# A change to a kernel

A Trainium2 kernel in raw Bass. Each change is traced through the code before it is run; then its result is given, and at the end why.

## The inputs

From the reference program:

~~~python
D_MODEL = 1024
BATCH = 1
SEQ = 256
DEPTH = 2
D_MIX = D_MODEL
DIFF_WIDTH = D_MIX // 2
DSA_WIDTH = D_MIX - DIFF_WIDTH
DIFF_HEADS = 4
DIFF_V_DIM = DIFF_WIDTH // DIFF_HEADS
DIFF_QK_DIM = DIFF_V_DIM // 2
DSA_HEADS = 4
DSA_HEAD_DIM = DSA_WIDTH // DSA_HEADS
IDX_HEADS = 8
IDX_DIM = 64
INDEX_TOPK = 256
ROPE_THETA = 500000.0
ROPE_FRACTION = 4
Q_BLOCK = 128
NORM_EPS = 1e-6
SUBLN_EPS = 1e-5
LN_EPS = 1e-6
SPLIT_SIZES = (
    DIFF_WIDTH, DIFF_WIDTH, DIFF_WIDTH, DIFF_WIDTH,
    DSA_WIDTH, DSA_WIDTH, DSA_WIDTH, DSA_WIDTH,
    IDX_HEADS * IDX_DIM, IDX_DIM, IDX_HEADS,
)
N_IN = sum(SPLIT_SIZES)
SPLIT_OFFSETS = [int(o) for o in np.cumsum(SPLIT_SIZES)[:-1]]
kernel_name = 'hybrid_diffattn_dsa_parallel_heads'
_drawn_inputs = setup_inputs
def setup_inputs(seed: int = 0) -> dict:
    key = jax.random.key(seed)
    ks = jax.random.split(key, 14)
    nrm = jax.random.normal
    f32 = jnp.float32
    return {
        'x': nrm(ks[0], (BATCH, SEQ, D_MODEL), f32),
        'positions': jnp.arange(SEQ, dtype=jnp.int32),
        'pre_norm_w': 1.0 + 0.02 * nrm(ks[1], (DEPTH, D_MODEL), f32),
        'post_norm_w': 1.0 + 0.02 * nrm(ks[2], (DEPTH, D_MODEL), f32),
        'w_in': nrm(ks[3], (DEPTH, D_MODEL, N_IN), f32) * D_MODEL ** -0.5,
        'w_out': nrm(ks[4], (DEPTH, D_MIX, D_MODEL), f32) * D_MIX ** -0.5,
        'lambda_q1': 0.1 * nrm(ks[5], (DEPTH, DIFF_QK_DIM), f32),
        'lambda_k1': 0.1 * nrm(ks[6], (DEPTH, DIFF_QK_DIM), f32),
        'lambda_q2': 0.1 * nrm(ks[7], (DEPTH, DIFF_QK_DIM), f32),
        'lambda_k2': 0.1 * nrm(ks[8], (DEPTH, DIFF_QK_DIM), f32),
        'diff_subln_w': 1.0 + 0.02 * nrm(ks[9], (DEPTH, DIFF_V_DIM), f32),
        'idx_k_norm_w': 1.0 + 0.02 * nrm(ks[10], (DEPTH, IDX_DIM), f32),
        'idx_k_norm_b': 0.02 * nrm(ks[11], (DEPTH, IDX_DIM), f32),
    }
def setup_inputs(seed=0):
    import zlib
    import numpy as np
    out = dict(_drawn_inputs(seed))
    spreads = {}
    factors = {}
    for name, (base, spread) in spreads.items():
        noise = np.random.default_rng([zlib.crc32(name.encode()), seed]).standard_normal(out[name].shape)
        drawn = base * np.exp(spread * noise) if base else spread * noise
        out[name] = __import__('jax').numpy.asarray(drawn.astype(out[name].dtype))
    for name, factor in factors.items():
        out[name] = (out[name] * factor).astype(out[name].dtype)
    return out
~~~

## The kernel

This version passes the check below. Parts that the changes do not touch are left out, as marked.

~~~python
from contextlib import ExitStack
import numpy as np
import concourse.bass as bass
from concourse import mybir
F32 = mybir.dt.float32
F32R = mybir.dt.float32r
I32 = mybir.dt.int32
ALU = mybir.AluOpType
ACT = mybir.ActivationFunctionType
AX = mybir.AxisListType
P = 128
DEPTH = 2
SEQ = 256
D_MODEL = 1024
WIDTH = 512
HEADS = 4
E = WIDTH // HEADS
# ... lines 18 to 25 left out
BLOCKS = SEQ // P
# ... lines 27 to 38 left out
IQ, MIXED, DG, SG, DQ, DK, SQ, SK, DV, SV = range(10)
PARTS = (8, 9, 3, 7, 0, 1, 4, 5, 2, 6)
TAIL_N = IDX_DIM + IDX_HEADS
CUT = (TAIL_N + WIDTH) // 2
# ... lines 43 to 52 left out
    return ([(0, 0), (0, 1), (1, 0), (1, 1)] if layer == 0 else [(0, 0), (1, 0), (0, 1), (1, 1)]) + REST
def place(layer, chunk, b):
    return order(layer).index((chunk, b))
HD = DIFF_QK // ROPE_FRACTION // 2
HS = E // ROPE_FRACTION // 2
NF = HD + HS
PRE_N = FREQ_AT + NF
XT_N = PRE_N + KT * SEQ
ROW = dict(lq1=DIFF_QK, lk1=DIFF_QK, lq2=DIFF_QK, lk2=DIFF_QK, ik_w=IDX_DIM, ik_b=IDX_DIM,
           post=D_MODEL, lam_init=1, one_minus=1)
AT = {}
# ... lines 64 to 73 stand in the diff
S_USES = 15
SCORES_IN_O = (2, 3, 8, 9)
SCORES_IN_S = tuple(j for j in range(S_USES) if j not in SCORES_IN_O)
class Count:
    def __init__(self, sem, per_layer, before=0):
        self.sem, self.per_layer, self.before = sem, per_layer, before
    def at(self, layer, n):
        return layer * self.per_layer + (self.before + n)
def build_trunk(nc, x, x_t, rows, w_in, w_out, scratch, out):
    ctx = ExitStack()
    with ctx:
# ... lines 85 to 90 left out
        def count(name, per_layer, before=0):
            return Count(sem(name), per_layer, before)
# ... lines 93 to 101 left out
        nat = sb("nat", [P, 2, BLOCKS, WIDTH])
        v_diff = sb("v_diff", [P, BLOCKS, WIDTH])
# ... lines 104 to 106 left out
        iqT = sb("iqT", [P, BLOCKS * HEADS * P])
        ikT = sb("ikT", [P, SEQ])
        dqT = sb("dqT", [P, BLOCKS * HEADS * P])
        dkT = sb("dkT", [P, HEADS, SEQ])
        sqT = sb("sqT", [P, BLOCKS * HEADS * P])
        skT = iqT[:, :].rearrange("p (f s) -> p f s", f=HEADS)
        xt = sb("xt_pbuf", [P, XT_N])
        pbuf = xt[:, PRE_N:XT_N].rearrange("p (a n) -> p a n", n=WIDTH)
        pT = sb("pT", [P, 3, WIDTH])
        mixn = sb("mixn", [P, 2, WIDTH])
# ... lines 117 to 127 left out
        ms_x, rx, ry = st[:, 8:10], st[:, 10:12], st[:, 14:16]
        ms_o, ro = st[:, 16:24], st[:, 24:32]
        ep = st[:, 32:48]
        lam_s, lam_e, neg_lam = st[:, 48:50], st[:, 50:52], st[:, 52:53]
        ik_st, ik_mv, ik_r, ik_e = st[:, 56:68], st[:, 68:72], st[:, 72:74], st[:, 74:76]
        spare = st[:, 76:77]
        iw = st[:, 80:96]
        neg_max = st[:, 96:112]
        sums = st[:, 112:128]
        inv = st[:, 128:144]
        sum_sq = st[:, 144:152]
# ... lines 139 to 145 stand in the diff
        O = [pb("bank_o0", [P, WIDTH]), pb("bank_o1", [P, WIDTH])]
        def score_bank(j):
            return O[j % 2] if j in SCORES_IN_O else S[j % 2]
        Y = [A, S]
        raw_landed = [count(f"raw_landed{i}", 16 * (UNITS // RING)) for i in range(RING)]
        hi_done = count("hi_done", UNITS)
        lo_done = count("lo_done", UNITS)
        corner_landed = [sem(f"corner_landed{c}") for c in range(2)]
        corner_hi = [sem(f"corner_hi{c}") for c in range(2)]
        corner_lo = sem("corner_lo")
        tile_landed = {k: sem(f"tile_landed{k}") for k in range(1, SINGLE - 1)}
# ... lines 157 to 172 left out
        t_filled = count("t_filled", T_USES, -T_IK)
        t_drained = count("t_drained", T_USES, -T_IK)
        s_filled = count("s_filled", S_USES)
        s_freed = count("s_freed", S_USES)
        exps_done = count("exps_done", S_USES - S_DIFF0)
        idx_used = count("idx_used", S_DIFF0)
        o_filled = count("o_filled", 4)
# ... lines 180 to 185 left out
        ro_ready = count("ro_ready", 2)
        ik_var = count("ik_var", 1)
        ik_rstd = count("ik_rstd", 1)
        ik_ready = count("ik_ready", 1)
        h_hi_done = count("h_hi_done", 4, -4)
        h_lo_done = count("h_lo_done", 4, -4)
        rope_done = count("rope_done", 5)
        iq_filled, iq_copied = sem("iq_filled"), sem("iq_copied")
        iq_squares, iq_landed = sem("iq_squares"), sem("iq_landed")
        dq_squares, sq_squares = count("dq_squares", 1), count("sq_squares", 1)
        iq_put = sem("iq_put")
# ... lines 197 to 205 stand in the diff
        lam_summed = count("lam_summed", 1)
        lam_exped = count("lam_exped", 1)
        y_split = sem("y_split")
        ident_ready = sem("ident_ready")
        neg_half_ready = sem("neg_half_ready")
        causal_ready = sem("causal_ready")
        angles_ready = sem("angles_ready")
        trig_ready = sem("trig_ready")
        pool_chain = count("pool_chain", POOL_STEPS)
        dve_chain = count("dve_chain", DVE_STEPS)
        pool_setup = sem("pool_setup")
        ends = (S[1], T[0])
        last_ms = st[:, 153:154]
        def chunk_width(u):
            return WIDTHS[u // 2] if u < IN_UNITS else WIDTH
        def unit(ring, u):
            return ring[:, u % RING, :, 0:chunk_width(u)]
        def weights(layer, u):
            if u < IN_UNITS:
                width = WIDTHS[u // 2]
                k0, c0, w = u % 2 * HALF * P, sum(WIDTHS[:u // 2]), w_in
            else:
                width = WIDTH
                k0, c0, w = (u - IN_UNITS) // 2 * HALF * P, (u - IN_UNITS) % 2 * WIDTH, w_out
            return w[layer, k0:k0 + HALF * P, c0:c0 + width].rearrange("(k p) n -> p k n", p=P)
# ... lines 231 to 233 left out
        def bank_of(layer, g):
            if layer == 0 and g in (2, 3):
                return S[g - 2]
# ... lines 237 to 250 left out
        y_w = pbuf[:, :, :].rearrange("p (b a) n -> p b (a n)", b=BLOCKS)
        ik_tmp = pbuf[:, 1, 0:2 * BLOCKS * 2 * HD].rearrange("p (t b d) -> p t b d", t=2, b=BLOCKS)
        def gathered(buf, s, parts=slice(0, P), slots=BLOCKS * HEADS):
            return buf[parts, :].rearrange("p (t s) -> p s t", s=slots)[:, s, :]
        def by_column(buf):
            return buf.rearrange("p (j c s) -> p s j c", j=SQUARES, c=LANES)
        block = ctx.enter_context(nc.Block())
        @block.sync
        def _(sp):
            cuts = [0, x_at(1)] + [x_at(FIRST_TILES * q) for q in range(1, 4)] + [XT_N]
            def put(n, buf, written):
                for i in range(SQUARES):
# ... lines 263 to 274 stand in the diff
            def turned(i):
                sp.dma_start(xt[:, cuts[i]:cuts[i + 1]], x_t[:, cuts[i]:cuts[i + 1]]).then_inc(xt_landed[i], 16)
            def first_tile(k, landed):
                sp.dma_start(tile(raw, k), weights(0, 0)[:, k:k + 1, :]).then_inc(landed, 16)
            turned(0)
            turned(1)
            first_tile(1, tile_landed[1])
            turned(2)
            first_tile(2, tile_landed[2])
            first_tile(3, raw_landed[0].sem)
            turned(3)
            sp.dma_start(piece(raw, 1, 0), weights(0, 1)[:, 0:FIRST_TILES, :]).then_inc(piece_landed, 16)
            turned(4)
            sp.dma_start(piece(raw, 1, 1), weights(0, 1)[:, FIRST_TILES:HALF, :]).then_inc(raw_landed[1].sem, 16)
            for u in range(2, RING):
                sp.dma_start(unit(raw, u), weights(0, u)).then_inc(raw_landed[u].sem, 16)
            for b in range(BLOCKS):
                sp.dma_start(xres[:, b, :], x[0, b * P:(b + 1) * P, :]).then_inc(x_landed[b], 16)
            for layer in range(DEPTH):
# ... lines 294 to 315 stand in the diff
                        sp.dma_start(prm[:, :], rows[0:1, :].to_broadcast([P, ROW_N])).then_inc(prm_landed.sem, 16)
                for u in range(RING):
                    if u == 0:
                        put_probs(layer, PS0)
                    if u == 1:
                        get_probs(layer, PS0)
                    if u == 2:
                        put_probs(layer, PS1)
                        get_probs(layer, PS1)
                    if layer < DEPTH - 1:
                        sp.wait_ge(lo_done.sem, lo_done.at(layer, UNITS - RING + u + 1))
                        sp.dma_start(unit(raw, u), weights(layer + 1, u)).then_inc(raw_landed[u].sem, 16)
                if layer < DEPTH - 1:
                    sp.wait_ge(y_read.sem, y_read.at(layer, 2))
                    sp.dma_start(prm[:, :], rows[layer + 1:layer + 2, :].to_broadcast([P, ROW_N])).then_inc(prm_landed.sem, 16)
            for b in range(BLOCKS):
                cuts = LAST_CUTS if b == 1 else CUTS
                for n, part in enumerate(cuts):
                    sp.wait_ge(x_ready.sem, x_ready.at(DEPTH, 2 * b + n + 1))
                    sp.dma_start(out[0, b * P:(b + 1) * P, part], xres[:, b, part]).then_inc(out_landed, 16)
            sp.wait_ge(out_landed, 16 * (len(CUTS) + len(LAST_CUTS)))
        @block.tensor
        def _(pe):
            def turn_x(layer, b):
                for n in range(2):
                    pe.wait_ge(x_ready.sem, x_ready.at(layer, 2 * b + n + 1))
                    pe.wait_ge(t_drained.sem, t_drained.at(layer, 2 * b + n - 1))
                    for k in range(HALF):
                        at = (HALF * n + k) * P
                        mm = pe.transpose(T[n][:, k * P:(k + 1) * P], xres[:, b, at:at + P], ident[:, :])
                    mm.then_inc(t_filled.sem, 1)
            def body(layer):
                def bank_t(j):
                    if layer or j >= T_IK + 2:
                        pe.wait_ge(t_drained.sem, t_drained.at(layer, j - 1))
                    return T[j % 2]
# ... lines 352 to 360 left out
                def turn(j, parts):
                    bank = bank_t(j)
                    for n, part in enumerate(parts):
                        mm = pe.transpose(bank[:, n * P:(n + 1) * P], part, ident[:, :])
                    mm.then_inc(t_filled.sem, 1)
                def turn_nat(j, slot, rope):
                    pe.wait_ge(rope_done.sem, rope_done.at(layer, rope))
                    for n in range(2):
                        turn(j + n, [nat[:, slot, b, f * P:(f + 1) * P] for f in (2 * n, 2 * n + 1) for b in range(BLOCKS)])
# ... lines 370 to 458 left out
                def index_logits(j, b, pairs):
                    banks, n = (bank_s(j), bank_s(j + 1)), P * (b + 1)
                    for i, pair in enumerate(pairs):
                        for odd in range(2):
                            rows_h = slice(IDX_DIM * odd, IDX_DIM * (odd + 1))
                            mm = pe.matmul(banks[odd][:, i * n:(i + 1) * n], gathered(iqT, b * HEADS + pair, rows_h),
# ... lines 465 to 467 left out
                def diff_scores(j, b, heads):
                    banks, n = (bank_s(j), bank_s(j + 1)), P * (b + 1)
                    for i, h in enumerate(heads):
                        for m in range(2):
                            rows_m = slice(DIFF_QK * m, DIFF_QK * (m + 1))
                            mm = pe.matmul(banks[m][:, i * n:(i + 1) * n], gathered(dqT, b * HEADS + h, rows_m),
                                           dkT[rows_m, h, 0:n], start=True, stop=True)
                            if i == len(heads) - 1:
                                mm.then_inc(s_filled.sem, 1)
                def dsa_scores(j, b, heads):
                    bank, n = bank_s(j), P * (b + 1)
                    for i, h in enumerate(heads):
# ... lines 480 to 488 stand in the diff
                    for h, parts in enumerate(tiles):
                        for t, part in enumerate(parts):
# ... lines 491 to 498 stand in the diff
                def out_part(half, b, n):
                    x_hi, x_lo = (m_hi, m_lo) if half == 0 else (h_hi, h_lo)
                    u, tok = IN_UNITS + 2 * half + n, slice(b * P, (b + 1) * P)
                    split = layer == DEPTH - 1 and (b, n) == (1, 1)
                    pe.wait_ge(lo_done.sem, lo_done.at(layer, u + 1))
                    for j, bank in enumerate(ends if split else Y[b][n:n + 1]):
                        width = SPLIT if split else WIDTH
                        part = slice(j * width, (j + 1) * width)
                        for i, (x, w) in enumerate(((x_hi, w_hi), (x_lo, w_hi), (x_hi, w_lo))):
                            for kk in range(HALF):
# ... lines 509 to 525 left out
                if layer == 0:
                    pe.wait_ge(proj_moved.sem, proj_moved.at(layer, 4))
                    pe.wait_ge(rope_done.sem, rope_done.at(layer, 1))
                    for n in range(2):
                        for f in range(HEADS):
                            mm = pe.transpose(S[n][:, f * P:(f + 1) * P], nat[:, 0, n, f * P:(f + 1) * P], ident[:, :])
# ... lines 532 to 535 left out
                turn(T_IK, [ik2[:, b, :, :].rearrange("p t d -> p (t d)") for b in range(BLOCKS)])
                first(8)
                pe.wait_ge(t_drained.sem, t_drained.at(layer, T_IK + 1))
                if layer:
                    pe.wait_ge(iq_landed, 16)
# ... lines 541 to 550 left out
                first(11)
                second(11)
                first(12)
                second(12)
                turn_nat(T_DK, 0, 3)
                first(13)
                pe.wait_ge(t_drained.sem, t_drained.at(layer, T_DK + 2))
                pe.wait_ge(dq_landed.sem, dq_landed.at(layer, dq_landed.per_layer))
                diff_scores(6, 0, range(HEADS))
                diff_scores(8, 1, (0, 1))
                second(13)
# ... lines 562 to 593 stand in the diff
                pe.wait_ge(prob_landed[PS0].sem, prob_landed[PS0].at(layer, 16))
                values(2, 0, v_dsa, [[gathered(pT[:, 0, :], h, slots=HEADS)] for h in range(HEADS)], place(layer, SV, 0) + 1)
                pe.wait_ge(t_drained.sem, t_drained.at(layer, T_MD0 + 1))
                out_part(0, 0, 0)
                turn_mix(T_MS0, 0, 2)
                pe.wait_ge(proj_moved.sem, proj_moved.at(layer, GROUPS))
                out_part(0, 0, 1)
                pe.wait_ge(t_drained.sem, t_drained.at(layer, T_MS0 + 1))
                out_part(1, 0, 0)
                pe.wait_ge(prob_landed[PS1].sem, prob_landed[PS1].at(layer, 16))
                values(3, 1, v_dsa, [[gathered(pT[:, 1:3, :].rearrange("p s n -> p (s n)"), 2 * h + t) for t in range(2)] for h in range(HEADS)],
                       place(layer, SV, 1) + 1)
                out_part(1, 0, 1).then_inc(y_done.sem, 1)
                pe.wait_ge(t_drained.sem, t_drained.at(layer, T_MD1 + 1))
                out_part(0, 1, 0).then_inc(out_unit_used.sem, 1)
                turn_mix(T_MS1, 1, 3)
                out_part(0, 1, 1).then_inc(out_unit_used.sem, 1)
                pe.wait_ge(t_drained.sem, t_drained.at(layer, T_MS1 + 1))
# ... lines 612 to 616 left out
            for _ in range(WARM_UP):
                pe.matmul(O[0][:, 0:P], mixn[:, 0, 0:P], mixn[:, 0, 0:P], start=True, stop=True)
# ... lines 619 to 622 left out
        def _(act):
            def split_hi(layer, u):
                if u >= RING:
# ... lines 626 to 628 left out
                    else:
                        act.wait_ge(proj_done.sem, proj_done.at(layer, place(layer, v // 2, 1) + 1))
                act.wait_ge(raw_landed[u % RING].sem, raw_landed[u % RING].at(layer, 16 * (u // RING + 1)))
                act.activation(unit(w_hi, u), unit(raw, u), ACT.Copy).then_inc(hi_done.sem, 1)
            def x_hi(layer, b):
                for n in range(2):
                    j = 2 * b + n
                    act.wait_ge(t_drained.sem, t_drained.at(layer, j + 1))
                    act.activation(h_hi[:, HALF * n:HALF * (n + 1), b * P:(b + 1) * P],
                                   pT[:, j % 3, :].rearrange("p (k t) -> p k t", k=HALF), ACT.Copy).then_inc(h_hi_done.sem, 1)
            def square_x(layer, b):
# ... lines 640 to 643 left out
                act.activation(nat[:, b, :, :].rearrange("p a n -> p (a n)"), xres[:, b, :], ACT.Square,
                               accum_out=ms_x[:, b:b + 1]).then_inc(x_squared.sem, 1)
            def turned(k):
                act.activation(h_hi[:, k, :], xt[:, x_at(k):x_at(k + 1)], ACT.Copy, scale=pre[:, 0, k:k + 1]).then_inc(turned_hi, 1)
            def high(part, landed, done):
                act.wait_ge(landed, 16)
                act.activation(part(w_hi), part(raw), ACT.Copy).then_inc(done, 1)
            def body(layer):
                def move(g):
# ... lines 653 to 660 left out
                    dst = {DG: gate[:, b, 0, CUT - TAIL_N:WIDTH], SG: gate[:, b, 1, :], DV: v_diff[:, b, :],
                           SV: v_dsa[:, b, :], IQ: nat[:, 0, b, :], DQ: nat[:, 1, b, :], DK: nat[:, 0, b, :],
                           SQ: nat[:, 1, b, :], SK: nat[:, 0, b, :]}[chunk]
                    if g == place(layer, 0, b):
# ... lines 665 to 671 left out
                    root = {DQ: rd, SQ: rs}.get(chunk, rx)
                    act.activation(dst, bank[:, 0:WIDTHS[chunk]], ACT.Silu if chunk in (DG, SG) else ACT.Copy,
                                   scale=root[:, b:b + 1]).then_inc(proj_moved.sem, 1)
                def relu(j):
# ... lines 676 to 678 left out
                    act.activation(pbuf[:, j % 4, :], score_bank(j)[:, :], ACT.Relu).then_inc(s_freed.sem, 1)
                def exps(j, b, n_rows):
                    n, r = P * (b + 1), 4 * (j % 4)
                    act.wait_ge(s_freed.sem, s_freed.at(layer, j + 1))
                    for i in range(n_rows):
                        terms = pbuf[:, j % 4, i * n:(i + 1) * n]
                        ins = act.activation(terms, terms, ACT.Exp, scale=-1.0,
                                             bias=neg_max[:, r + i:r + i + 1], accum_out=sums[:, r + i:r + i + 1])
                    ins.then_inc(exps_done.sem, 1)
                def square_o(b):
                    act.wait_ge(o_filled.sem, o_filled.at(layer, b + 1))
                    for h in range(HEADS):
                        ins = act.activation(mixn[:, b, h * E:(h + 1) * E], O[b][:, h * E:(h + 1) * E], ACT.Square,
                                             accum_out=ms_o[:, HEADS * b + h:HEADS * b + h + 1])
                    ins.then_inc(o_squared.sem, 1)
                def square_y(b, n):
                    def square(bank, width, total, at=0):
                        act.activation(nat[:, b, n, at:at + width], bank[:, 0:width], ACT.Square, scale=D_MODEL ** -0.5,
                                       accum_out=total).then_inc(y_squared.sem, 1)
                    total = ep[:, 2 * b + n:2 * b + n + 1]
                    if layer == DEPTH - 1 and (b, n) == (1, 1):
                        act.wait_ge(y_split, 1)
                        square(ends[0], SPLIT, total)
                        act.wait_ge(y_done.sem, y_done.at(layer, 2))
                        square(ends[1], SPLIT, last_ms, SPLIT)
# ... lines 704 to 797 left out
            turned(0)
            high(lambda ring: corner(ring, 1), corner_landed[1], corner_hi[1])
            act.wait_ge(xt_landed[1], 16)
            turned(1)
            high(lambda ring: tile(ring, 1), tile_landed[1], tile_hi)
            act.wait_ge(xt_landed[2], 16)
            turned(2)
            high(lambda ring: tile(ring, 2), tile_landed[2], tile_hi)
            turned(3)
            high(lambda ring: tile(ring, 3), raw_landed[0].sem, hi_done.sem)
            act.wait_ge(xt_landed[3], 16)
            turned(4)
            turned(5)
            high(lambda ring: piece(ring, 1, 0), piece_landed, piece_hi)
            act.wait_ge(xt_landed[4], 16)
            turned(6)
            turned(7)
# ... lines 815 to 822 left out
        def _(dve):
# ... lines 824 to 827 left out
            def drain_x(layer, b):
                for n in range(2):
                    j = 2 * b + n
                    dve.wait_ge(t_filled.sem, t_filled.at(layer, j + 1))
# ... lines 832 to 834 left out
                    dve.tensor_tensor(pT[:, j % 3, :].rearrange("p (k t) -> p k t", k=HALF),
                                      T[j % 2][:, :].rearrange("p (k t) -> p k t", k=HALF), w, ALU.mult).then_inc(t_drained.sem, 1)
                for n in range(2):
# ... lines 838 to 840 left out
                    dve.tensor_tensor(h_lo[part], pT[:, j % 3, :].rearrange("p (k t) -> p k t", k=HALF),
                                      h_hi[part].bitcast(F32), ALU.subtract).then_inc(h_lo_done.sem, 1)
            def body(layer):
# ... lines 844 to 851 left out
                    settle()
                def drain(j, dst, scale=None):
                    dve.wait_ge(t_filled.sem, t_filled.at(layer, j + 1))
                    if scale is None:
                        ins = dve.tensor_copy(dst, T[j % 2][:, 0:dst.free_size()])
                    else:
                        ins = dve.tensor_scalar(dst, T[j % 2][:, :], scale, None, ALU.mult)
                    ins.then_inc(t_drained.sem, 1)
                def drain_pair(j, dst, scale=None):
                    for n in range(2):
# ... lines 862 to 871 stand in the diff
                    part = (slice(None), slice(0, HALF), slice(b * P, (b + 1) * P))
                    src = T[j % 2][:, :].rearrange("p (k t) -> p k t", k=HALF)
                    if weight is None:
                        link(dve.tensor_copy(dst_hi[part], src))
                        ins = dve.tensor_tensor(dst_lo[part], src, dst_hi[part].bitcast(F32), ALU.subtract)
                    else:
                        link(dve.tensor_scalar(dst_hi[part], src, weight, None, ALU.mult))
                        ins = dve.scalar_tensor_tensor(out=dst_lo[part], in0=src, scalar=weight, in1=dst_hi[part].bitcast(F32),
                                                       op0=ALU.mult, op1=ALU.subtract)
                    ins.then_inc(t_drained.sem, 1)
                def index_key():
                    dve.wait_ge(proj_moved.sem, proj_moved.at(layer, place(layer, MIXED, 1) + 1))
# ... lines 884 to 912 left out
                def index_sum(j, b, heads):
                    dve.wait_ge(s_freed.sem, s_freed.at(layer, j + 1))
                    n = P * (b + 1)
                    for i, h in enumerate(heads):
                        first = causal[:, P:SEQ] if b == 0 else causal[:, :]
                        ins = dve.scalar_tensor_tensor(out=work[b][:, :], in0=pbuf[:, j % 4, i * n:(i + 1) * n],
                                                       scalar=iw[:, IDX_HEADS * b + h:IDX_HEADS * b + h + 1],
                                                       in1=first if h == 0 else work[b][:, :], op0=ALU.mult, op1=ALU.add)
                        if i < len(heads) - 1:
                            link(ins)
                    ins.then_inc(idx_used.sem, 1)
                    dve.wait_ge(idx_used.sem, idx_used.at(layer, j + 1))
                def choose(b, rounds):
                    for _ in range(rounds):
                        link(dve.max(top8[:, :], work[b][:, :]))
                        link(dve.match_replace(work[b][:, :], top8[:, :], work[b][:, :], TAKEN))
                def mask_unchosen(b):
                    link(dve.tensor_scalar(work[b][:, :], work[b][:, :], TAKEN_ABOVE, NEG, ALU.is_gt, ALU.mult))
                    if b == 0:
# ... lines 932 to 939 stand in the diff
                                                       -1.0, -TAKEN, ALU.add, ALU.min, neg_max[:, r + i:r + i + 1])
                    ins.then_inc(s_freed.sem, 1)
                def combine(j, b, n_heads, kept_at):
                    n, r = P * (b + 1), 4 * (j % 4)
                    dve.wait_ge(exps_done.sem, exps_done.at(layer, j + 2 - S_DIFF0))
                    first, second = sums[:, r:r + n_heads], sums[:, r + 4:r + 4 + n_heads]
                    ratio, kept = inv[:, r + 4:r + 4 + n_heads], sum_sq[:, HEADS * b + kept_at:HEADS * b + kept_at + n_heads]
                    mark(dve.scalar_tensor_tensor(out=kept, in0=first, scalar=E * SUBLN_EPS, in1=first, op0=ALU.mult, op1=ALU.mult))
                    link(dve.reciprocal(ratio, second))
                    link(dve.scalar_tensor_tensor(out=ratio, in0=ratio, scalar=neg_lam, in1=first, op0=ALU.mult, op1=ALU.mult))
                    for i in range(n_heads):
                        p0 = pbuf[:, j % 4, i * n:(i + 1) * n]
                        p1 = pbuf[:, j % 4 + 1, i * n:(i + 1) * n]
                        ins = dve.scalar_tensor_tensor(out=p0, in0=p1, scalar=inv[:, r + 4 + i:r + 5 + i], in1=p0, op0=ALU.mult, op1=ALU.add)
                        if i < n_heads - 1:
                            mark(ins)
                    ins.then_inc(combined.sem, 1)
                def gated(o, scalars):
                    b, mixer = o % 2, o // 2
                    for h in range(HEADS):
                        part = slice(h * E, (h + 1) * E)
                        ins = dve.scalar_tensor_tensor(out=mixn[:, b, part], in0=O[b][:, part], scalar=scalars[h],
                                                       in1=gate[:, b, mixer, part], op0=ALU.mult, op1=ALU.mult)
                    ins.then_inc(mixn_ready.sem, 1)
                def gate_diff(b):
                    dve.wait_ge(ro_ready.sem, ro_ready.at(layer, b + 1))
                    gated(b, [ro[:, HEADS * b + h:HEADS * b + h + 1] for h in range(HEADS)])
                def gate_dsa(b):
                    for use in ((12,), (13, 14))[b]:
                        r, n = 4 * (use % 4), 4 if b == 0 else 2
                        mark(dve.reciprocal(inv[:, r:r + n], sums[:, r:r + n]))
                    settle()
                    dve.wait_ge(o_filled.sem, o_filled.at(layer, 3 + b))
                    gated(2 + b, [inv[:, (h if b == 0 else 4 * (1 + h // 2) + h % 2):][:, 0:1] for h in range(HEADS)])
                def weight_y(b):
# ... lines 975 to 978 left out
                    if layer == DEPTH - 1 and b == 1:
                        dve.wait_ge(y_squared.sem, y_squared.at(layer, 4))
                        weigh(ends[0], slice(WIDTH, WIDTH + SPLIT))
                        dve.wait_ge(y_squared.sem, y_squared.at(layer, 5))
                        ins = weigh(ends[1], slice(WIDTH + SPLIT, D_MODEL))
# ... lines 984 to 1000 left out
                lam_a, lam_b = pbuf[:, 0, 0:DIFF_QK], pbuf[:, 0, DIFF_QK:2 * DIFF_QK]
# ... lines 1002 to 1004 left out
                if layer:
                    turn_squares(0, 1, iq_squares)
                split_lo(layer, 8)
                index_key()
                if layer == 0:
                    for n in range(2):
                        dve.wait_ge(iq_filled, n + 1)
                        to = iqT[:, :].rearrange("p (t s) -> p s t", s=BLOCKS * HEADS)[:, HEADS * n:HEADS * (n + 1), :]
                        dve.tensor_copy(to, S[n][:, :].rearrange("p (s t) -> p s t", s=HEADS)).then_inc(iq_copied, 1)
                split_lo(layer, 9)
                drain(T_IK, ikT[:, :])
# ... lines 1016 to 1026 left out
                if layer:
                    dve.wait_ge(iq_put, 16 * SQUARES)
                turn_squares(1, 2, dq_squares.sem)
                choose(0, 4)
                split_lo(layer, 13)
                choose(0, 4)
                mask_unchosen(0)
                split_lo(layer, 14)
                choose(1, 1)
                drain_pair(T_DK, dkT)
                choose(1, 2)
                split_lo(layer, 15)
                mask_scores(6, 0, 4, causal[:, P:SEQ])
                mask_scores(7, 0, 4, causal[:, P:SEQ])
                choose(1, 2)
                dve.wait_ge(lam_exped.sem, lam_exped.at(layer, 1))
                link(dve.tensor_tensor(neg_lam, lam_e[:, 1:2], lam_e[:, 0:1], ALU.subtract))
                link(dve.tensor_tensor(neg_lam, neg_lam, param("lam_init"), ALU.subtract))
# ... lines 1045 to 1066 stand in the diff
                split_lo(layer, 20)
                gate_diff(0)
                split_lo(layer, 21)
                mask_scores(13, 1, 2, work[1][:, :])
                mask_scores(14, 1, 2, work[1][:, :])
                turn_probs(PS1, 14)
                dve.wait_ge(subln_ready.sem, subln_ready.at(layer, 1))
# ... lines 1074 to 1081 stand in the diff
                weight_y(0)
                residual(0)
                drain_mix(T_MS1, h_hi, h_lo, 1)
                if layer < DEPTH - 1:
                    split_lo(layer + 1, 0)
                    split_lo(layer + 1, 1)
                    drain_x(layer + 1, 0)
                weight_y(1)
                if layer < DEPTH - 1:
                    split_lo(layer + 1, 2)
                residual(1)
                assert steps[0] == DVE_STEPS, steps[0]
            dve.memset(mixn[:, 0, 0:P], 0.0).then_inc(warm_ready, 1)
# ... lines 1095 to 1102 left out
            def low(part, hi, n, done):
                dve.wait_ge(hi, n)
                dve.tensor_tensor(part(w_lo), part(raw), part(w_hi).bitcast(F32), ALU.subtract).then_inc(done, 1)
# ... lines 1106 to 1126 left out
        def _(pool):
# ... lines 1128 to 1141 left out
            def rotary_tables():
                pool.wait_ge(trig_ready, 1)
                for t, heads, half, at in ((0, IDX_HEADS, HD, 0), (2, HEADS, HS, HD)):
                    sin, cos = (trig[:, 4 + i, :].rearrange("p (b f) -> p b f", b=BLOCKS)[:, :, None, at:at + half]
                                .to_broadcast([P, BLOCKS, heads, half]) for i in range(2))
                    c, s = (tab[:, t + i, :].rearrange("p (b h d) -> p b h d", b=BLOCKS, h=heads) for i in range(2))
# ... lines 1148 to 1169 left out
            def body(layer):
# ... lines 1171 to 1175 left out
                def inverse_root(dst, src, floor, tmp, signal):
                    link(pool.tensor_tensor(tmp, src, floor, ALU.add))
                    pool.tensor_tensor(dst, tmp, neg_half[:, 0:dst.free_size()], ALU.pow).then_inc(signal.sem, 1)
                def rope(chunk, heads, half, table):
                    pool.wait_ge(proj_moved.sem, proj_moved.at(layer, place(layer, chunk, 1) + 1))
                    order = (IQ, DQ, DK, SQ, SK).index(chunk)
                    slot = order % 2
                    if order:
                        pool.wait_ge(rope_done.sem, rope_done.at(layer, order))
                    v = nat[:, slot, :, :].rearrange("p b (h d) -> p (b h) d", h=heads)
# ... lines 1186 to 1195 left out
                rope(IQ, IDX_HEADS, HD, 0)
# ... lines 1197 to 1201 left out
                rope(DQ, 2 * HEADS, HD, 0)
                rope(DK, 2 * HEADS, HD, 0)
                rope(SQ, HEADS, HS, 2)
                rope(SK, HEADS, HS, 2)
                for b in range(BLOCKS):
                    pool.wait_ge(o_squared.sem, o_squared.at(layer, b + 1))
                    part = slice(HEADS * b, HEADS * (b + 1))
                    pool.wait_ge(combined.sem, combined.at(layer, 1 + 2 * b))
# ... lines 1210 to 1239 left out
def kernel(x, positions, pre_norm_w, post_norm_w, w_in, w_out, lambda_q1, lambda_k1, lambda_q2, lambda_k2,
# ... lines 1241 to 1249 left out
    x_t = np.asarray(x).reshape(SEQ, KT, P).transpose(2, 1, 0).reshape(P, KT * SEQ)
    pos = f(np.asarray(positions).reshape(BLOCKS, P).T).view(np.float32)
    w_cols = np.concatenate([np.asarray(w_in)[:, :, p * WIDTH:min((p + 1) * WIDTH, N_IN)] for p in PARTS], axis=2)
    arrays = {
        "x": f(x), "x_t": f(np.concatenate([np.asarray(pre_norm_w).reshape(DEPTH * KT, P).T, np.asarray(diff_subln_w).T, pos,
                                                        np.broadcast_to(freqs, (P, NF)), x_t], axis=1)),
        "rows": f(np.concatenate([np.asarray(a) for a in (lambda_q1, lambda_k1, lambda_q2, lambda_k2,
                                                          idx_k_norm_w, idx_k_norm_b, post_norm_w)] + [consts], axis=1)),
        "w_in": f(w_cols), "w_out": f(w_out),
    }
# ... lines 1260 to 1266 stand in the diff
~~~

## The check

Each version is built for the chip and then run in the instruction-level simulator with its race detector on. The run must end, and the outputs must be finite and agree with the reference within bounds. A version can fail by a data race, a semaphore race, a deadlock, NaN or inf, wrong values, a read of memory that it has not written, or a refusal by the build. The simulator fills memory that was never written with NaN and refuses most reads of bytes that still belong to an earlier tile.

## Change 1, to the kernel above

~~~diff
--- before.py
+++ after.py
@@ -64,10 +64,11 @@
 for _name, _n in ROW.items():
     AT[_name] = (sum(ROW[x] for x in AT), sum(ROW[x] for x in AT) + _n)
 ROW_N = sum(ROW.values())
-T_IK, T_DK, T_PD0, T_PD1A, T_SK, T_PD1B = 4, 5, 7, 8, 9, 11
-T_MD0, T_MD1, T_MS0, T_MS1 = 12, 13, 14, 15
-T_USES = 16
-PS0, PS1 = range(3, 5)
+T_IK, T_DK, T_SK = 4, 5, 7
+T_MD0, T_MD1, T_MS0, T_MS1 = 9, 10, 11, 12
+T_USES = 13
+IQS, DQS, SQS, PD0, PD1A, PD1B, PS0, PS1 = range(8)
+SLOT = {PD0: 0, PD1A: 1, PD1B: 2, PS0: 0}
 LANES = 32
 SQUARES = P // LANES
 S_IDX, S_DIFF0, S_DIFF1, S_DSA0, S_DSA1 = 0, 6, 8, 12, 13
@@ -139,7 +140,7 @@
         subln = st[:, 152:153]
         rd, rs = st[:, 154:156], st[:, 156:158]
         squares = mixn[:, :, :].rearrange("p b n -> p (b n)")
-        prob_buf = {PS0: dkT[:, 0:2, :].rearrange("p f t -> p (f t)"), PS1: dqT[:, :]}
+        prob_buf = {PD0: mixn[:, 0, :], PD1A: nat[:, 1, 0, :], PD1B: nat[:, 1, 1, :], PS0: dkT[:, 0:2, :].rearrange("p f t -> p (f t)"), PS1: dqT[:, :]}
         A = [pb("bank_a0", [P, WIDTH]), pb("bank_a1", [P, WIDTH])]
         S = [pb("bank_s0", [P, WIDTH]), pb("bank_s1", [P, WIDTH])]
         T = [pb("bank_t0", [P, WIDTH]), pb("bank_t1", [P, WIDTH])]
@@ -197,9 +198,9 @@
         dq_put, sq_put = count("dq_put", 16 * SQUARES), count("sq_put", 16 * SQUARES)
         dq_landed, sq_landed = count("dq_landed", 16), count("sq_landed", 16)
         rq_ready = count("rq_ready", BLOCKS)
-        prob_squares = count("prob_squares", 2)
-        prob_put = {n: count(f"prob_put{n}", 16 * SQUARES) for n in range(PS0, PS1 + 1)}
-        prob_landed = {n: count(f"prob_landed{n}", 16) for n in range(PS0, PS1 + 1)}
+        prob_squares = count("prob_squares", 5)
+        prob_put = {n: count(f"prob_put{n}", 16 * SQUARES) for n in range(PD0, PS1 + 1)}
+        prob_landed = {n: count(f"prob_landed{n}", 16) for n in range(PD0, PS1 + 1)}
         subln_ready = count("subln_ready", 1)
         combined = count("combined", 3)
         mixn_ready = count("mixn_ready", 4, 2)
@@ -263,12 +264,13 @@
                     to = scratch[n].rearrange("(j r) i m -> i r j m", j=SQUARES)[i]
                     sp.dma_start(to, buf[i * LANES:(i + 1) * LANES, :].rearrange("r (j m) -> r j m", j=SQUARES)).then_inc(written, 16)
             def put_probs(layer, n):
-                sp.wait_ge(prob_squares.sem, prob_squares.at(layer, n - PS0 + 1))
+                sp.wait_ge(prob_squares.sem, prob_squares.at(layer, n - PD0 + 1))
                 put(n, prob_buf[n], prob_put[n].sem)
             def get_probs(layer, n):
                 sp.wait_ge(prob_put[n].sem, prob_put[n].at(layer, 16 * SQUARES))
-                sp.wait_ge(o_filled.sem, o_filled.at(layer, 1 if n == PS0 else 2))
-                dst = pT[:, 0, :] if n == PS0 else pT[:, 1:3, :].rearrange("p s n -> p (s n)")
+                if n >= PS0:
+                    sp.wait_ge(o_filled.sem, o_filled.at(layer, 1 if n == PS0 else 2))
+                dst = pT[:, 1:3, :].rearrange("p s n -> p (s n)") if n == PS1 else pT[:, SLOT[n], :]
                 sp.dma_start(dst, scratch[n].rearrange("p i m -> p (i m)")).then_inc(prob_landed[n].sem, 16)
             def get(n, dst, landed):
                 sp.dma_start(dst[:, :], scratch[n].rearrange("p i m -> p (i m)")).then_inc(landed, 16)
@@ -294,22 +296,29 @@
                 for u in range(UNITS - RING):
                     if layer and u == 8:
                         sp.wait_ge(iq_squares, 1)
-                        put(0, squares, iq_put)
+                        put(IQS, squares, iq_put)
                     if layer and u == 9:
                         sp.wait_ge(iq_put, 16 * SQUARES)
-                        get(0, iqT, iq_landed)
+                        get(IQS, iqT, iq_landed)
                     if u == 13:
                         sp.wait_ge(dq_squares.sem, dq_squares.at(layer, 1))
-                        put(1, squares, dq_put.sem)
+                        put(DQS, squares, dq_put.sem)
                     if u == 14:
                         sp.wait_ge(dq_put.sem, dq_put.at(layer, 16 * SQUARES))
-                        get(1, dqT, dq_landed.sem)
+                        get(DQS, dqT, dq_landed.sem)
                     if u == 16:
                         sp.wait_ge(sq_squares.sem, sq_squares.at(layer, 1))
-                        put(2, squares, sq_put.sem)
+                        put(SQS, iqT, sq_put.sem)
+                        put_probs(layer, PD0)
                     if u == 17:
                         sp.wait_ge(sq_put.sem, sq_put.at(layer, 16 * SQUARES))
-                        get(2, sqT, sq_landed.sem)
+                        get(SQS, sqT, sq_landed.sem)
+                        put_probs(layer, PD1A)
+                        get_probs(layer, PD0)
+                    if u == 18:
+                        put_probs(layer, PD1B)
+                        get_probs(layer, PD1A)
+                        get_probs(layer, PD1B)
                     sp.wait_ge(lo_done.sem, lo_done.at(layer, u + 1))
                     sp.dma_start(unit(raw, u + RING), weights(layer, u + RING)).then_inc(raw_landed[u % RING].sem, 16)
                     if layer == 0 and u == 1:
@@ -480,9 +489,6 @@
                         mm = pe.matmul(bank[:, i * n:(i + 1) * n], gathered(sqT, b * HEADS + h),
                                        skT[:, h, 0:n], start=True, stop=True)
                     mm.then_inc(s_filled.sem, 1)
-                def turn_probs(j, use, b, heads):
-                    n = P * (b + 1)
-                    turn(j, [pbuf[:, use % 4, i * n + t * P:i * n + (t + 1) * P] for i in range(heads) for t in range(b + 1)])
                 def values(o, b, v, tiles, moved):
                     pe.wait_ge(proj_moved.sem, proj_moved.at(layer, moved))
                     pe.wait_ge(mixn_ready.sem, mixn_ready.at(layer, o - 1))
@@ -491,8 +497,6 @@
                             mm = pe.matmul(O[o % 2][:, h * E:(h + 1) * E], part, v[:, t, h * E:(h + 1) * E],
                                            start=(t == 0), stop=(t == len(parts) - 1))
                     mm.then_inc(o_filled.sem, 1)
-                def slot(i, n):
-                    return pT[:, i, n * P:(n + 1) * P]
                 def turn_mix(j, i, o):
                     pe.wait_ge(mixn_ready.sem, mixn_ready.at(layer, o + 1))
                     turn(j, [mixn[:, i, k * P:(k + 1) * P] for k in range(HALF)])
@@ -562,32 +566,27 @@
                 first(14)
                 second(14)
                 first(15)
-                pe.wait_ge(combined.sem, combined.at(layer, 1))
-                turn_probs(T_PD0, 6, 0, HEADS)
                 diff_scores(10, 1, (2, 3))
                 second(15)
-                pe.wait_ge(combined.sem, combined.at(layer, 2))
-                turn_probs(T_PD1A, 8, 1, 2)
                 first(16)
                 second(16)
                 turn_nat(T_SK, 0, 5)
                 first(17)
-                pe.wait_ge(combined.sem, combined.at(layer, 3))
-                turn_probs(T_PD1B, 10, 1, 2)
                 pe.wait_ge(t_drained.sem, t_drained.at(layer, T_SK + 2))
                 pe.wait_ge(sq_landed.sem, sq_landed.at(layer, sq_landed.per_layer))
                 dsa_scores(12, 0, range(HEADS))
-                pe.wait_ge(t_drained.sem, t_drained.at(layer, T_PD0 + 1))
-                values(0, 0, v_diff, [[slot(0, h)] for h in range(HEADS)], place(layer, DV, 0) + 1)
                 second(17)
                 first(18)
+                pe.wait_ge(prob_landed[PD0].sem, prob_landed[PD0].at(layer, 16))
+                values(0, 0, v_diff, [[gathered(pT[:, 0, :], h, slots=HEADS)] for h in range(HEADS)], place(layer, DV, 0) + 1)
                 dsa_scores(13, 1, (0, 1))
                 dsa_scores(14, 1, (2, 3))
-                pe.wait_ge(t_drained.sem, t_drained.at(layer, T_PD1B + 1))
-                values(1, 1, v_diff, [[slot(1 + h // 2, 2 * (h % 2) + t) for t in range(2)] for h in range(HEADS)],
-                       place(layer, DV, 1) + 1)
                 second(18)
                 turn_mix(T_MD0, 0, 0)
+                pe.wait_ge(prob_landed[PD1A].sem, prob_landed[PD1A].at(layer, 16))
+                pe.wait_ge(prob_landed[PD1B].sem, prob_landed[PD1B].at(layer, 16))
+                values(1, 1, v_diff, [[gathered(pT[:, 1 + h // 2, :], 2 * (h % 2) + t, slots=HEADS) for t in range(2)] for h in range(HEADS)],
+                       place(layer, DV, 1) + 1)
                 first(19)
                 second(19)
                 turn_mix(T_MD1, 1, 1)
@@ -862,10 +861,13 @@
                         drain(j + n, dst[:, 2 * n:2 * n + 2, :].rearrange("p f t -> p (f t)"), scale)
                 def turn_squares(slot, rope, done):
                     dve.wait_ge(rope_done.sem, rope_done.at(layer, rope))
-                    dve.transpose(by_column(squares), nat[:, slot, :, :].rearrange("p b (f j c) -> p (b f) j c", j=SQUARES, c=LANES)).then_inc(done, 1)
+                    dve.transpose(by_column(iqT[:, :] if rope == 4 else squares), nat[:, slot, :, :].rearrange("p b (f j c) -> p (b f) j c", j=SQUARES, c=LANES)).then_inc(done, 1)
                 def turn_probs(n, use):
-                    dve.wait_ge(exps_done.sem, exps_done.at(layer, use + 1 - S_DIFF0))
-                    probs = pbuf[:, 0, :] if n == PS0 else pbuf[:, 1:3, :].rearrange("p s n -> p (s n)")
+                    if n >= PS0:
+                        dve.wait_ge(exps_done.sem, exps_done.at(layer, use + 1 - S_DIFF0))
+                    else:
+                        dve.wait_ge(combined.sem, combined.at(layer, n - PD0 + 1))
+                    probs = pbuf[:, 1:3, :].rearrange("p s n -> p (s n)") if n == PS1 else pbuf[:, use % 4, :]
                     dve.transpose(by_column(prob_buf[n]), probs.rearrange("p (s j c) -> p s j c", j=SQUARES, c=LANES)).then_inc(prob_squares.sem, 1)
                 def drain_mix(j, dst_hi, dst_lo, b, weight=None):
                     dve.wait_ge(t_filled.sem, t_filled.at(layer, j + 1))
@@ -932,8 +934,8 @@
                         link(dve.tensor_tensor(work[b][:, :], work[b][:, :], causal[:, P:SEQ], ALU.min))
                 def mask_scores(j, b, n_rows, mask):
                     dve.wait_ge(s_filled.sem, s_filled.at(layer, j + 1))
-                    if j in (10, 11):
-                        dve.wait_ge(t_filled.sem, t_filled.at(layer, T_PD0 + 1))
+                    if j in (10, 12, 14):
+                        dve.wait_ge(prob_squares.sem, prob_squares.at(layer, {10: 1, 12: 2, 14: 3}[j]))
                     n, r = P * (b + 1), 4 * (j % 4)
                     for i in range(n_rows):
                         ins = dve.tensor_tensor_reduce(pbuf[:, j % 4, i * n:(i + 1) * n], score_bank(j)[:, i * n:(i + 1) * n], mask,
@@ -1045,22 +1047,24 @@
                 combine(6, 0, HEADS, 0)
                 mask_scores(8, 1, 2, causal[:, :])
                 mask_scores(9, 1, 2, causal[:, :])
+                turn_squares(1, 4, sq_squares.sem)
                 dve.wait_ge(dq_put.sem, dq_put.at(layer, 16 * SQUARES))
-                turn_squares(1, 4, sq_squares.sem)
+                turn_probs(PD0, 6)
                 split_lo(layer, 16)
                 combine(8, 1, 2, 0)
-                drain(T_PD0, pT[:, 0, :])
+                dve.wait_ge(sq_squares.sem, sq_squares.at(layer, 1))
+                turn_probs(PD1A, 8)
                 mask_scores(10, 1, 2, causal[:, :])
                 mask_scores(11, 1, 2, causal[:, :])
                 split_lo(layer, 17)
+                choose(1, 1)
+                combine(10, 1, 2, 2)
+                turn_probs(PD1B, 10)
                 choose(1, 2)
-                drain(T_PD1A, pT[:, 1, :])
-                combine(10, 1, 2, 2)
-                choose(1, 1)
                 mask_unchosen(1)
+                dve.wait_ge(sq_put.sem, sq_put.at(layer, 16 * SQUARES))
                 drain_pair(T_SK, skT)
                 split_lo(layer, 18)
-                drain(T_PD1B, pT[:, 2, :])
                 mask_scores(12, 0, 4, work[0][:, :])
                 split_lo(layer, 19)
                 turn_probs(PS0, 12)
@@ -1074,8 +1078,8 @@
                 drain_mix(T_MD0, m_hi, m_lo, 0, subln)
                 gate_diff(1)
                 split_lo(layer, 22)
+                gate_dsa(0)
                 drain_mix(T_MD1, m_hi, m_lo, 1, subln)
-                gate_dsa(0)
                 drain_mix(T_MS0, h_hi, h_lo, 0)
                 split_lo(layer, 23)
                 gate_dsa(1)
@@ -1260,7 +1264,7 @@
     nc = bacc.Bacc("TRN2", target_bir_lowering=False, num_devices=1)
     args = [nc.dram_tensor(f"in_{name}", a.shape, mybir.dt.from_np(a.dtype), kind="ExternalInput").ap() for name, a in arrays.items()]
     result = nc.dram_tensor("out", (1, SEQ, D_MODEL), F32, kind="ExternalOutput").ap()
-    scratch = [nc.dram_tensor(f"turned{i}", (P, SQUARES, (HEADS if i == PS0 else BLOCKS * HEADS) * LANES), F32).ap() for i in range(PS1 + 1)]
+    scratch = [nc.dram_tensor(f"turned{i}", (P, SQUARES, (HEADS if i in SLOT else BLOCKS * HEADS) * LANES), F32).ap() for i in range(PS1 + 1)]
     build_trunk(nc, *args, scratch, result)
     r = run_bass_kernel_spmd(nc, [{f"in_{name}": a for name, a in arrays.items()}], core_ids=[0])
     return r.results[0]["out"]
~~~

### Trace

1. Hunks in order.
- Constants: the PD transposes leave the T numbering. T_SK 7, T_MD0 9, T_MD1 10, T_MS0 11, T_MS1 12, T_USES 13. Scratch indices become 0 to 7.
- `prob_buf`: PD0 in mixn[:, 0], PD1A and PD1B in nat[:, 1, 0] and nat[:, 1, 1].
- Semaphores: prob_squares has 5 per layer; prob_put and prob_landed cover 3 to 7.
- SP: `put_probs` counts from PD0, `get_probs` picks a pT slot, SQ squares leave from iqT, and new puts and gets stand at u = 16, 17, 18.
- PE: `turn_probs` and `slot` go; values(0) and values(1) wait on prob_landed; values(1) follows turn_mix(T_MD0).
- DVE: turn_squares at rope 4 writes iqT; `turn_probs` serves PD; mask_scores waits on prob_squares; gate_dsa(0) moves before drain_mix(T_MD1).
- Scratch: narrow shape for i in SLOT.

2. Shapes. PD0, PD1A, PD1B and PS0 are 3 to 6, all in SLOT, so scratch is (128, 4, 128), which is 512 per row and matches a 512-wide buffer. PS1 = 7 has 256 × 4 = 1024, matching dqT. All PD sources are SBUF, legal for the DVE transpose and for DMA.

3. Layout. `by_column` stores segment s of four at stride 4. For use 8, segment = 2i + t with n = 256; values(1) reads `gathered(pT[:, 1 + h // 2, :], 2 * (h % 2) + t, slots=HEADS)`. Head 3, t = 1 reads slot 2, segment 3, which is use 10's head i = 1, t = 1. PD0 has segment = h. The indices agree.

4. pbuf reuse. Use 6 is slot 2, 8 is slot 0, 10 is slot 2, 12 is slot 0, 14 is slot 2. mask_scores(10) overwrites slot 2 and waits for prob_squares 1; 12 waits for 2; 14 waits for 3. Slots 3 and 1 were read as p1 by combine(6) and combine(8), whose completion `combined` the turns waited for. The DVE increments run in the order PD0, PD1A, PD1B, PS0, PS1, hence 1 to 5, as `n - PD0 + 1` expects.

5. Does PD0 overwrite DQ squares still leaving mixn? `dve.wait_ge(dq_put.sem, ...)` stands before turn_probs(PD0). ACT square_o(0) writes mixn[:, 0] only after o_filled 1, which follows prob_landed[PD0], hence the finished put.

6. nat slot 1: PD1A overwrites what turn_squares(1, 4) read, and `dve.wait_ge(sq_squares.sem, ...)` stands between. square_y(1, n) writes there much later, after values(1) has seen both landings. No overlap is found.

7. iqT: the SQ squares are written after mask_scores(9), which waited for s_filled 10, so PE's index logits are complete. skT aliases iqT; drain_pair(T_SK) follows `dve.wait_ge(sq_put.sem, ...)`. This is ordered.

8. pT: get PS0 waits for o_filled 1 and get PS1 for o_filled 2, so values(0) and values(1) have read slots 0 to 2. Earlier x users of pT end before the PD turns in DVE order.

9. Is u = 18 reached? RING is not printed. UNITS is 24 by the unit numbers (split_lo reaches 23), and UNITS // RING wants a divisor. Rings of 6 would take 3 × 48 KiB beside roughly 109 KiB of other buffers, above the 208 KiB usable; 3 or 4 gives a range reaching 18.

10. Progress. SP at u = 16 needs sq_squares and prob_squares 1, both issued on DVE before split_lo(16). At u = 17 it needs prob_squares 2, before split_lo(17). At u = 18 it needs prob_squares 3, before split_lo(18). gate_dsa(0) waits for o_filled 3; PE's values(2) needs turn_mix(T_MD1), whose bank_t(10) needs only T_SK's second drain, and gates 0 and 1. It needs no drain of T_MD1, so the move makes no cycle. turn_mix(T_MD0) has read mixn[:, 0] before gate_dsa(0), since drain_mix(T_MD0) saw its t_filled.

11. Bank parity. Formerly T_MD0 to T_MS1 were 12, 13, 14, 15 in T[0], T[1], T[0], T[1]. Now 9, 10, 11, 12 are in T[1], T[0], T[1], T[0]. T_USES is odd, so next layer's use 0 is T[0], directly after use 12 in T[0]. turn_x's wait is at(1, -1) = 13 - 4 - 1 = 8 drains, uses 4 to 11, so it does not cover use 12. Does anything else? The printed `pe.wait_ge(t_drained.sem, t_drained.at(layer, T_MS1 + 1))` stands late in the PE body, and the next layer's turns appear in no printed line before it. That closes the crossing, as far as printed.

12. Other fixed users of T: `ends = (S[1], T[0])`, unchanged. In out_part, `split = layer == DEPTH - 1 and (b, n) == (1, 1)`, so in layer 1 out_part(0, 1, 1) writes S[1] and then T[0]. PE order: wait for T_MD1's drain, out_part(0, 1, 0), turn_mix(T_MS1, 1, 3), out_part(0, 1, 1), and only then the wait for T_MS1 + 1. turn_mix(12) calls bank_t(12), which returns T[12 % 2] = T[0]. The four transposes fill T[0][:, 0:512]. The next call's matmuls for j = 1 write T[0] again.

13. Does a wait separate them? out_part's printed wait is lo_done for unit 21, i.e. count 22, which DVE reaches at split_lo(21), long before drain_mix(T_MS1). It says nothing about T[0]. The rest of out_part, lines 509 on, is left out, so a wait there cannot be read. Under the old numbers, T_MS1 = 15 was in T[1] and T_MS0 = 14 in T[0] had been waited for by `T_MS0 + 1`, so none was needed.

14. The reader: drain_mix(T_MS1, h_hi, h_lo, 1) waits for t_filled, then copies `src = T[j % 2]` = T[0] into h_hi and reads it a second time for h_lo. PE meanwhile goes from S[1] to T[0] after 12 matmuls, while DVE may still be in gate_dsa(1), weight_y(0) or residual(0). Nothing printed orders read and write. The Trainium skill's PSUM page says two engines on one bank and quadrant must be kept apart by semaphore, as a matmul write against a VectorE read collides. If PE wins, the mix transposes are also lost and the values are wrong.

15. Weighing. Layouts, counts, scratch reuse and progress hold. The fault is the parity flip: T_MS1 now shares T[0] with the split last output, and PE overwrites it with no wait for the DVE drain. It is met in the last layer on every run, and an ordering check would report it before any comparison of values. Wrong values rank second. The forecast is a data race on PSUM bank T[0].

Verdict before the run: it fails with a data race (chance of passing: 6 in 100).

### Result

The version failed with a data race.

~~~text
PsumBankConflict: PSUM bank conflict (core 0): DVE READ(bank_t0) and the earlier PE WRITE(bank_t0) both use PSUM bank 4, partitions 0-31, and nothing orders them: the earlier instruction is PE instruction #1365 and engine DVE is only synchronized with PE instructions through #1349.
Prior Instruction I-2064 :  PE Matmult out=[dt.float32@bank_t0_set:[[512, 128], [1, 256]]] in=[dt.float32r@w_hi_set+3840:[[8192, 128], [1, 256]], dt.float32r@m_hi_set+896:[[1024, 128], [1, 128]]] start_tensor_calc=False stop_tensor_calc=False tile_size=(128, 128) tile_position=(0, 0) 
Current Instruction I-3252 : DVE TensorCopy wait:S[t_filled]>=22 out=[dt.float32r@h_hi_set+128:[[2048, 128], [256, 4], [1, 128]]] in=[dt.float32@bank_t0_set:[[512, 128], [1, 512]]]  update:S[dve_chain]++1
~~~

## Trying a fix

Steps 11 to 15 found it: PE #1365, the fourth `T[0]` matmul of `out_part(0, 1, 1)`, is unordered with DVE's `t_filled>=22` read, layer 1's `T_MS1`. `ends` must follow the flipped parity to `T[1]`, whose last use, `T_MS0`, PE already waits for.

~~~diff
--- before.py
+++ after.py
@@ -216,5 +216,5 @@
         dve_chain = count("dve_chain", DVE_STEPS)
         pool_setup = sem("pool_setup")
-        ends = (S[1], T[0])
+        ends = (S[1], T[1])
         last_ms = st[:, 153:154]
         def chunk_width(u):
~~~

PE, ACT and DVE all reach the split bank through `ends`, so they move together. The wait for `T_MS0 + 1` before `out_part(1, 0, 0)` frees `T[1]`, and use 12 keeps `T[0]` to itself. No count or space changes. A left-out line that names the bank directly is the main risk. The failure came late in layer 1, so little remains that could hide a second fault. Chance of passing: 90 in 100.

The patched version passed the check.

The pass confirms that the conflict on `bank_t0` is gone and that no second fault showed behind it; the patched version was not run on a chip. The patch cures the fault and gives up neither an overlap nor a part of the change. Another place to mend is `out_part`: a wait for `T_MS1 + 1` before the first write to `T[0]` would order PE after the drain, but would give up that overlap.

## Why change 1 failed

The rule is that two engines on one PSUM bank and quadrant need a semaphore between them; the Trainium skill's PSUM page says so, and the check enforces it. Before the change, `T[0]` held `T_MS0`, whose drain PE had already waited for before `out_part(1, 0, 0)`, while `T_MS1` stood in the other bank. A chip could be harmed where PE's write meets or precedes DVE's read: a collision or overwritten transposes (not run).

The trace in hindsight. Steps 12 to 14 decided it: bank parity, the late wait and DVE's read of T[0]. One detail of step 14 is false: DVE cannot still be in `gate_dsa(1)` when PE goes on to T[0], because `turn_mix(T_MS1, 1, 3)` waits for `mixn_ready.at(layer, 4)`, the count that `gate_dsa(1)` gives. `weight_y(0)` and `residual(0)` remain between that and the read, so the conclusion stands. Recounted: 13 - 4 - 1 = 8 drains, count 22 for unit 21, and 12 matmuls before T[0] all hold. Step 9 rested on an unprinted RING and an unadded "roughly 109 KiB"; the message's w_hi partition step of 8192 = RING·4·512 gives RING 4, so u reaches 19. Steps 11 and 13 leaned on left-out lines; the message confirms no covering wait in `out_part`, and the patched version passes with the layer crossing as it was. Step 15's wrong values would be an effect of the same fault.

To carry over. When a change removes uses from a counter that picks banks by parity, recompute the bank of every remaining use and check each place that names a bank directly, such as a borrowed output bank, against the last wait before it.
